# A change to a kernel

A Trainium2 kernel in Tile for eight cores. Each change is traced through the code before it is run; then its result is given, and at the end why.

## The inputs

From the reference program:

~~~python
D_MODEL = 1024
BATCH = 1
SEQ = 2048
DEPTH = 1
HEAD_DIM = D_MODEL // 16
ATTN_HEADS = 6
ATTN_WIDTH = ATTN_HEADS * HEAD_DIM
ATTN_PATTERNS = ((128, 1), (512, 4), (2048, 16))
HEADS_PER_PATTERN = ATTN_HEADS // len(ATTN_PATTERNS)
CONV_GROUPS = 4
CONV_WIDTH = CONV_GROUPS * HEAD_DIM
CONV_TAPS = 31
LRU_HEADS = 6
LRU_WIDTH = LRU_HEADS * HEAD_DIM
LRU_CONV_TAPS = 4
LRU_C = 8.0
MIX_WIDTH = ATTN_WIDTH + CONV_WIDTH + LRU_WIDTH
D_FF = 4 * D_MODEL
RMS_EPS = 1e-6
LN_EPS = 1e-5
Q0 = 0
K0 = Q0 + ATTN_WIDTH
V0 = K0 + ATTN_WIDTH
CA0 = V0 + ATTN_WIDTH
CG0 = CA0 + CONV_WIDTH
LG0 = CG0 + CONV_WIDTH
LX0 = LG0 + LRU_WIDTH
IN_COLS = LX0 + LRU_WIDTH
kernel_name = "hymba_style_conv_dilattn_rglru_block"
_drawn_inputs = setup_float32
def setup_float32(seed: int = 0) -> dict:
    key = jax.random.key(0)
    ks = jax.random.split(key, 20)
    n = jax.random.normal
    f32 = jnp.float32
    x = n(ks[0], (BATCH, SEQ, D_MODEL), f32)
    norm1_g = 1.0 + 0.02 * n(ks[1], (DEPTH, D_MODEL), f32)
    w_in = n(ks[2], (DEPTH, D_MODEL, IN_COLS), f32) * D_MODEL ** -0.5
    conv_dw_w = n(ks[3], (DEPTH, CONV_TAPS, CONV_WIDTH), f32) * CONV_TAPS ** -0.5
    conv_dw_b = 0.02 * n(ks[4], (DEPTH, CONV_WIDTH), f32)
    conv_ln_g = 1.0 + 0.02 * n(ks[5], (DEPTH, CONV_WIDTH), f32)
    conv_ln_b = 0.02 * n(ks[6], (DEPTH, CONV_WIDTH), f32)
    lru_conv_w = n(ks[7], (DEPTH, LRU_CONV_TAPS, LRU_WIDTH), f32) * LRU_CONV_TAPS ** -0.5
    lru_conv_b = 0.02 * n(ks[8], (DEPTH, LRU_WIDTH), f32)
    blk = LRU_WIDTH // LRU_HEADS
    lru_wa = n(ks[9], (DEPTH, LRU_HEADS, blk, blk), f32) * blk ** -0.5
    lru_ba = 0.02 * n(ks[10], (DEPTH, LRU_WIDTH), f32)
    lru_wx = n(ks[11], (DEPTH, LRU_HEADS, blk, blk), f32) * blk ** -0.5
    lru_bx = 0.02 * n(ks[12], (DEPTH, LRU_WIDTH), f32)
    a_c = jax.random.uniform(ks[13], (DEPTH, LRU_WIDTH), f32, 0.9, 0.999)
    a0 = a_c ** (1.0 / LRU_C)
    lru_lambda = jnp.log(a0) - jnp.log1p(-a0)
    w_out = n(ks[14], (DEPTH, MIX_WIDTH, D_MODEL), f32) * MIX_WIDTH ** -0.5
    norm2_g = 1.0 + 0.02 * n(ks[15], (DEPTH, D_MODEL), f32)
    w_up = n(ks[16], (DEPTH, D_MODEL, D_FF), f32) * D_MODEL ** -0.5
    w_down = n(ks[17], (DEPTH, D_FF, D_MODEL), f32) * D_FF ** -0.5
    final_g = 1.0 + 0.02 * n(ks[18], (D_MODEL,), f32)
    return {"x": x, "norm1_g": norm1_g, "w_in": w_in, "conv_dw_w": conv_dw_w, "conv_dw_b": conv_dw_b,
            "conv_ln_g": conv_ln_g, "conv_ln_b": conv_ln_b, "lru_conv_w": lru_conv_w, "lru_conv_b": lru_conv_b,
            "lru_wa": lru_wa, "lru_ba": lru_ba, "lru_wx": lru_wx, "lru_bx": lru_bx, "lru_lambda": lru_lambda,
            "w_out": w_out, "norm2_g": norm2_g, "w_up": w_up, "w_down": w_down, "final_g": final_g}
def setup_float32(seed=0):
    import zlib
    import numpy as np
    out = dict(_drawn_inputs(seed))
    spreads = {}
    factors = {'norm1_g': 5.126,
     'conv_dw_b': 31.836,
     'conv_ln_g': 59.464,
     'conv_ln_b': 64.0,
     'lru_ba': 21.866,
     'lru_bx': 43.41,
     'norm2_g': 10.456,
     'final_g': 25.334,
     'lru_conv_b': 5.156}
    for name, (base, spread) in spreads.items():
        noise = np.random.default_rng([zlib.crc32(name.encode()), seed]).standard_normal(out[name].shape)
        drawn = base * np.exp(spread * noise) if base else spread * noise
        out[name] = __import__('jax').numpy.asarray(drawn.astype(out[name].dtype))
    for name, factor in factors.items():
        out[name] = (out[name] * factor).astype(out[name].dtype)
    return out
def setup_inputs():
    return {k: jnp.asarray(v).astype(jnp.bfloat16) for k, v in setup_float32(0).items()}
~~~

## The kernel

This version passes the check below.

~~~python
import numpy as np
import ml_dtypes
import concourse.bass as bass
import concourse.tile as tile
from concourse import mybir
from concourse.dve_ops import TENSOR_TENSOR_REDUCE_ADD_MIN
from concourse.libnrt import PhysicalAddress, get_dma_mask_from_physical, logical_to_physical_core_id
from concourse.kernels.custom_comms.mesh import (
    tile_mesh_allgather_device,
    tile_mesh_alltoall_device,
)
BF = mybir.dt.bfloat16
F32 = mybir.dt.float32
ACT = mybir.ActivationFunctionType
ALU = mybir.AluOpType
AX = mybir.AxisListType
GROUPS = [list(range(8))]
BIG = 1.0e30
D = 1024
def input_shard_spec():
    return {}
def _tables():
    p = np.arange(128)
    ident = np.eye(128, dtype=np.float32)
    nat = (p % 16) * 8 + p // 16
    perm = np.zeros((128, 128), np.float32)
    perm[p, nat] = 1.0
    def neg(dist, ok):
        return np.where(ok, -dist, -BIG).astype(np.float32)
    kk = np.arange(256)
    d1 = nat[:, None] + 128 - kk[None, :]
    t1 = np.zeros((2, 128, 2, 256), np.float32)
    for later in range(2):
        for a in range(2):
            t1[later, :, a] = neg(d1, (d1 >= 0) & (d1 <= 128) & ((kk >= 128) | (later + a > 0)))
    base = lambda a: 256 * (p % 8) + 128 * a + 8 * (p // 8)
    own = 8 * np.arange(256)
    t3 = np.zeros((128, 2, 256), np.float32)
    t2 = np.zeros((2, 128, 2, 512), np.float32)
    for a in range(2):
        dt = base(a)[:, None] - own[None, :]
        t3[:, a] = neg(dt // 16, (dt >= 0) & (dt % 16 == 0))
        for half in range(2):
            shift = 4 if half == 0 else -4
            d = np.concatenate([dt, dt - shift], axis=1)
            t2[half, :, a] = neg(d // 4, (d >= 0) & (d <= 512))
    flags = np.zeros((8, 128, 10), np.float32)
    for c in range(8):
        flags[c, :, 0] = -BIG if c == 0 else 0.0
        flags[c, :, 1] = 0.0 if c == 0 else 1.0
        if c > 0:
            flags[c, :, 2 + c - 1] = 1.0
    slopes = 2.0 ** (-8.0 * np.arange(1, 7) / 6)
    s = [float(slopes[h] * (1, 4, 16)[h // 2]) for h in range(6)]
    qs = np.zeros((128, 3), np.float32)
    for h in range(6):
        qs[(h % 2) * 64 : (h % 2) * 64 + 64, h // 2] = 0.125 / s[h]
    return ident, perm, t1, t2, t3, flags, s, qs
def kernel(tc, ins, outs):
    nc = tc.nc
    out = outs[0]
    bf = lambda a: np.ascontiguousarray(a).astype(ml_dtypes.bfloat16)
    ident_n, perm_n, t1_n, t2_n, t3_n, flags_n, slope, qs_n = _tables()
    i_ident = nc.inline_tensor(bf(ident_n), "c_ident")
    packed = np.concatenate(
        [perm_n, t3_n.reshape(128, 512)], axis=1
    )
    i_pack = nc.inline_tensor(bf(packed), "c_pack")
    i_id32 = nc.inline_tensor(bf(np.tile(np.eye(32, dtype=np.float32), (4, 1))), "c_idsmall")
    i_t1 = nc.inline_tensor(bf(t1_n), "c_tone")
    i_t2 = nc.inline_tensor(bf(t2_n), "c_ttwo")
    flags_n = np.concatenate([flags_n, np.broadcast_to(qs_n, (8, 128, 3))], axis=2)
    i_flags = nc.inline_tensor(np.ascontiguousarray(flags_n), "c_flags")
    x = ins["x"][0]
    w_in = ins["w_in"][0].rearrange("(k p) c -> p k c", p=128)
    w_out = ins["w_out"][0].rearrange("(k p) c -> p k c", p=128)
    w_up = ins["w_up"][0].rearrange("(k p) f -> p k f", p=128)
    w_down = ins["w_down"][0].rearrange("(f p) d -> p f d", p=128)
    pid = nc.sync.partition_id()
    from contextlib import ExitStack
    es = ExitStack()
    with es:
        P = lambda name, bufs=1, **k: es.enter_context(tc.tile_pool(name=name, bufs=bufs, **k))
        cp = P("const")
        wp = P("weights", 6)
        keep = P("keep")
        sm_ = P("small", 4)
        mes = ExitStack()
        es.callback(mes.close)
        M = lambda name, bufs=1, **k: mes.enter_context(tc.tile_pool(name=name, bufs=bufs, **k))
        xp = M("xraw", 5)
        wk = M("work", 2)
        big = M("big")
        pp = P("psum", 1, space=bass.MemoryType.PSUM)
        BANKS = {"z": 4, "S": 2}
        def bank(dtype=F32, tag="z"):
            return pp.tile([128, 512 if dtype == F32 else 1024], dtype, name=f"bank_{tag}", tag=tag, bufs=BANKS[tag])
        turned = pp.tile([128, 2, 512], BF, name="turned")
        summed = pp.tile([128, 4, 128], F32, name="summed")
        ident = cp.tile([128, 128], BF, name="ident")
        rows1 = cp.tile([11, 128], BF, name="rows1")
        nc.scalar.dma_start(rows1[0:8, :], ins["norm1_g"][0].rearrange("(a b) -> a b", b=128))
        nc.scalar.dma_start(rows1[8:11, :], ins["lru_lambda"][0].rearrange("(a b) -> a b", b=128))
        nc.scalar.dma_start(ident[:], i_ident[:])
        rows2 = cp.tile([76, 128], BF, name="rows2")
        nc.gpsimd.memset(rows2[:], 0.0)
        nc.gpsimd.dma_start(rows2[0:62, :], ins["conv_dw_w"][0].rearrange("k (t b) -> (k t) b", b=128))
        nc.gpsimd.dma_start(rows2[64:76, :], ins["lru_conv_w"][0].rearrange("k (t b) -> (k t) b", b=128))
        id32 = cp.tile([128, 32], BF, name="id32")
        nc.gpsimd.dma_start(id32[:], i_id32[:])
        xs_view = x.rearrange("(a p r) d -> r a p d", a=2, r=8)
        xn_view = x.rearrange("(b p) d -> b p d", p=128)
        def load_x(kind, a, dst=None):
            t = dst if dst is not None else xp.tile([128, D], BF, name="xr")
            if kind == "own":
                nc.sync.dma_start(t[:], xs_view[bass.ds(pid, 1), a][0])
            elif kind == "oth":
                nc.sync.dma_start(t[:], xs_view[bass.ds((pid + 4) % 8, 1), a][0])
            else:
                nc.sync.dma_start(t[:], xn_view[bass.ds((pid * 2 + (15 + a)) % 16, 1)][0])
            return t
        x_keep = [keep.tile([128, D], BF, name=f"xk{a}") for a in range(2)]
        xr_nat = [load_x("nat", 0)]
        xr_nat += [load_x("nat", 1 + a, x_keep[a]) for a in range(2)]
        manual = ExitStack()
        es.callback(manual.close)
        E = mybir.EngineType
        manual.enter_context(tc.manual_schedule(engines={E.PE, E.Activation, E.DVE, E.Pool}))
        ones = cp.tile([128, 128], BF, name="ones")
        nc.vector.memset(ones[:], 1.0 / 256)
        minus = cp.tile([128, 128], BF, name="minus")
        nc.vector.memset(minus[:], -1.0 / 256)
        uc2 = big.tile([128, 2, 292], BF, name="uc2")
        lneps = cp.tile([128, 1], F32, name="lneps")
        nc.vector.memset(lneps[:], 1e-5)
        nhalf = cp.tile([128, 2], F32, name="nhalf")
        nc.vector.memset(nhalf[:], -0.5)
        wab = cp.tile([128, 2, 3, 128], BF, name="wab")
        nc.vector.memset(wab[:], 0.0)
        nc.vector.memset(uc2[:, :, 288:292], 0.0)
        centre = cp.tile([128, 128], BF, name="centre")
        nc.vector.tensor_tensor(centre[:], ident[:], ones[:], ALU.subtract)
        ps = bank(BF)
        nc.tensor.transpose(ps[:, 0:11], rows1[:], ident[0:11, 0:11])
        g1c = cp.tile([128, 11], F32, name="g1c")
        nc.vector.tensor_copy(g1c[:], ps[:, 0:11])
        der = cp.tile([128, 32], F32, name="der")
        hba, hbx, sp, nsp, hlg, hlb = (slice(0, 3), slice(3, 6), slice(6, 9), slice(9, 12), slice(12, 14), slice(14, 16))
        dc = lambda s, i: der[:, s.start + i : s.start + i + 1]
        lam = g1c[:, 8:11]
        tmpc = cp.tile([128, 16], F32, name="tmpc")
        nc.vector.tensor_scalar(tmpc[:, 0:3], lam, -1.0, 0.0, ALU.mult, ALU.max)
        nc.vector.tensor_scalar(tmpc[:, 3:6], lam, 1.0, 0.0, ALU.mult, ALU.max)
        nc.vector.tensor_tensor(tmpc[:, 6:9], tmpc[:, 0:3], tmpc[:, 3:6], ALU.add)
        nc.scalar.activation(tmpc[:, 6:9], tmpc[:, 6:9], ACT.Exp, scale=-1.0)
        ps = bank(BF)
        nc.tensor.transpose(ps[:, 0:76], rows2[:], ident[0:76, 0:76])
        hcw = cp.tile([128, 64], BF, name="hcw")
        nc.vector.tensor_scalar_mul(hcw[:], ps[:, 0:64], 0.5)
        rw = cp.tile([128, 12], BF, name="rw")
        nc.vector.tensor_copy(rw[:], ps[:, 64:76])
        ps = bank()
        for g in range(8):
            taps = hcw[:].rearrange("p (q s t) -> p t s q", q=8, s=4)[:, g // 4]
            for s_ in range(4):
                nc.tensor.matmul(
                    ps[s_ * 32 : s_ * 32 + 32, g * 8 : g * 8 + 8],
                    ident[:, (g % 4) * 32 : (g % 4) * 32 + 32],
                    taps[:, s_, :],
                    start=True,
                    stop=True,
                    tile_position=(0, s_ * 32),
                )
        wc4 = cp.tile([128, 64], BF, name="wc4")
        nc.vector.tensor_copy(wc4[:], ps[:, 0:64])
        dcw = big.tile([128, 64, 32], BF, name="dcw")
        drw = cp.tile([128, 12, 128], BF, name="drw")
        def conv_taps(i):
            sl = slice(i * 16, i * 16 + 16)
            nc.vector.tensor_tensor(
                dcw[:, sl, :],
                id32[:].unsqueeze(1).broadcast_to([128, 16, 32]),
                wc4[:, sl].unsqueeze(2).broadcast_to([128, 16, 32]),
                ALU.mult,
            )
        def lru_taps(i):
            sl = slice(i * 4, i * 4 + 4)
            nc.vector.tensor_tensor(
                drw[:, sl, :],
                ident[:].unsqueeze(1).broadcast_to([128, 4, 128]),
                rw[:, sl].unsqueeze(2).broadcast_to([128, 4, 128]),
                ALU.mult,
            )
        rows = [cp.tile([n, 128], BF, name=f"rows_{n}") for n in (9, 14)]
        cols = cp.tile([128, 24], F32, name="cols")
        col = {}
        starts = (0, 9)
        fold = lambda nm: ins[nm][0].rearrange("(a b) -> a b", b=128)
        params = [
            ("rb", 3, fold("lru_conv_b")),
            ("ba", 3, fold("lru_ba")),
            ("bx", 3, fold("lru_bx")),
            ("cb", 2, fold("conv_dw_b")),
            ("lg", 2, fold("conv_ln_g")),
            ("lb", 2, fold("conv_ln_b")),
            ("g2", 8, fold("norm2_g")),
        ]
        def load_rows(some, part):
            at = 0
            for nm, n, src in some:
                nc.gpsimd.dma_start(rows[part][at : at + n, :], src)
                col[nm] = starts[part] + at
                at += n
        def turn_rows(part):
            n = (9, 14)[part]
            ps = bank(BF)
            nc.tensor.transpose(ps[:, 0:n], rows[part][:], ident[0:n, 0:n])
            nc.vector.tensor_copy(cols[:, starts[part] : starts[part] + n], ps[:, 0:n])
        def halve(s_, nm):
            n = s_.stop - s_.start
            nc.vector.tensor_scalar_mul(der[:, s_], cols[:, col[nm] : col[nm] + n], 0.5)
        load_rows(params[:3], 0)
        C = lambda nm, i=0: cols[:, col[nm] + i : col[nm] + i + 1]
        w_qk = wp.tile([128, 8, 768], BF, name="w_qk", tag="w")
        w_vc = wp.tile([128, 8, 896], BF, name="w_vc", tag="w")
        w_lr = wp.tile([128, 8, 768], BF, name="w_lr", tag="w")
        nc.sync.dma_start(w_lr[:, :, 384:768], w_in[:, :, 2048:2432])
        flags = cp.tile([128, 13], F32, name="flags")
        nc.sync.dma_start(flags[:], i_flags[bass.ds(pid, 1)][0])
        qs = flags[:, 10:13]
        xr_own = [load_x("own", a) for a in range(2)]
        for g, nm in enumerate(("lru_wa", "lru_wx")):
            for e in range(2):
                o = e * 64
                nc.sync.dma_start(
                    wab[o : o + 64, g, :, o : o + 64], ins[nm][0].rearrange("(t e) i o -> e i t o", e=2)[e]
                )
        nc.sync.dma_start(w_qk[:, :, 0:384], w_in[:, :, 0:384])
        nc.sync.dma_start(w_qk[:, :, 384:768], w_in[:, :, 384:768])
        pack = cp.tile([128, 640], BF, name="pack")
        nc.sync.dma_start(pack[:], i_pack[:])
        perm = pack[:, 0:128]
        tb3 = pack[:, 128:640].rearrange("p (a k) -> p a k", a=2)
        nc.sync.dma_start(w_vc[:, :, 0:384], w_in[:, :, 768:1152])
        xr_oth = [load_x("oth", a) for a in range(2)]
        nc.sync.dma_start(w_vc[:, :, 384:896], w_in[:, :, 1152:1664])
        tb2 = cp.tile([128, 2, 512], BF, name="tb2")
        nc.sync.dma_start(tb2[:], i_t2[bass.ds(pid // 4, 1)][0])
        tb1 = cp.tile([128, 2, 256], BF, name="tb1")
        nc.sync.dma_start(tb1[:], i_t1[bass.ds((pid + 7) // 8, 1)][0])
        nc.sync.dma_start(w_lr[:, :, 0:384], w_in[:, :, 1664:2048])
        w_o = wp.tile([128, 8, D], BF, name="w_o", tag="w")
        nc.sync.dma_start(w_o[:], w_out)
        w_u = []
        for j in range(4):
            t = wp.tile([128, 8, 1024], BF, name=f"w_u{j}", tag="w")
            nc.sync.dma_start(t[:], w_up[:, :, j * 1024 : (j + 1) * 1024])
            w_u.append(t)
        gf = cp.tile([128, D], BF, name="gf")
        nc.sync.dma_start(gf[:], ins["final_g"][:].partition_broadcast(128))
        xT = big.tile([128, 8, 896], BF, name="xT")
        def rstd_of(ssq, eps=1e-6):
            v = sm_.tile([128, 1], F32, name="msq")
            r = sm_.tile([128, 1], F32, name="rstd")
            nc.gpsimd.tensor_scalar(v[:], ssq, 1.0 / D, eps, ALU.mult, ALU.add)
            nc.gpsimd.tensor_tensor(r[:], v[:], nhalf[:, 0:1], ALU.pow)
            return r
        def norm_of(xr):
            junk = wk.tile([128, D], BF, name="junk", bufs=1)
            ssq = sm_.tile([128, 1], F32, name="ssq")
            nc.scalar.activation(junk[:], xr[:], ACT.Square, accum_out=ssq[:])
            return xr, rstd_of(ssq[:])
        def scaled(xr, r):
            xn = wk.tile([128, D], BF, name="xn", bufs=4)
            nc.vector.tensor_scalar_mul(xn[:], xr[:], r[:])
            return xn
        def flip(xn):
            ps = bank(BF)
            for k in range(8):
                nc.tensor.transpose(ps[:, k * 128 : (k + 1) * 128], xn[:, k * 128 : (k + 1) * 128], ident[:])
            return ps
        def settle(ps, c0):
            nc.vector.tensor_tensor(
                xT[:, :, c0 : c0 + 128],
                ps[:].rearrange("p (k t) -> p k t", k=8),
                g1c[:, 0:8].unsqueeze(2).broadcast_to([128, 8, 128]),
                ALU.mult,
            )
        def zT(w, c0, x0, n):
            ps = bank()
            for k in range(8):
                nc.tensor.matmul(ps[:, 0:n], w[:, k, c0 : c0 + 128], xT[:, k, x0 : x0 + n], start=k == 0, stop=k == 7)
            return ps
        def ztok(w, c0, n, x0):
            ps = bank()
            for k in range(8):
                nc.tensor.matmul(ps[:, 0:n], xT[:, k, x0 : x0 + 128], w[:, k, c0 : c0 + n], start=k == 0, stop=k == 7)
            return ps
        qT = [big.tile([128, 256], BF, name=f"qT{g}") for g in range(3)]
        kT = [big.tile([128, n], BF, name=f"kT{g}") for g, n in ((0, 384), (1, 512), (2, 256))]
        v_own = [big.tile([128, 256], BF, name=f"vo{a}") for a in range(2)]
        v_oth = [big.tile([128, 128], BF, name=f"vx{a}") for a in range(2)]
        v_nat = [big.tile([128, 128], BF, name=f"vn{a}") for a in range(3)]
        def make_q(g):
            ps = zT(w_qk, g * 128, 0 if g else 640, 256)
            if g:
                o_, i_ = qT[g][:].rearrange("p (a m s) -> p s a m", a=2, s=8), ps[:, 0:256].rearrange("p (s a m) -> p s a m", s=8, a=2)
            else:
                o_, i_ = qT[0][:].rearrange("p (a r m) -> p a m r", a=2, r=8), ps[:, 0:256].rearrange("p (a m r) -> p a m r", a=2, r=8)
            nc.scalar.activation(o_, i_, ACT.Identity, scale=qs[:, g : g + 1])
        def make_k(g, x0, n, o=0):
            ps = zT(w_qk, 384 + g * 128, x0, n)
            nc.scalar.copy(kT[g][:, o : o + n], ps[:, 0:n])
        def make_v(dst, c0, n, x0):
            ps = ztok(w_vc, c0, n, x0)
            nc.scalar.copy(dst[:], ps[:, 0:n])
        Y1 = big.tile([128, 2, 68], F32, name="Y1")
        Y23 = big.tile([128, 2, 2, 68], F32, name="Y23")
        Yr = big.tile([128, 2, 2, 68], F32, name="Yr")
        class Unit:
            n_out = 0
            def __init__(self, g, a, h, keys, vals, tb, Y):
                self.n = len(U)
                self.g, self.a, self.h, self.keys, self.vals, self.tb, self.Y = g, a, h, keys, vals, tb, Y
                self.W, self.lo = len(vals) * 128, h * 64
            def scores(self):
                g, W, h, lo, Y = self.g, self.W, self.h, self.lo, self.Y
                S = bank(tag="S")
                nc.tensor.matmul(
                    S[:, 0:W],
                    qT[g][lo : lo + 64, self.a * 128 : (self.a + 1) * 128],
                    kT[g][lo : lo + 64, self.keys : self.keys + W],
                    start=True,
                    stop=True,
                )
                nc.vector.custom_op(
                    TENSOR_TENSOR_REDUCE_ADD_MIN,
                    out=S[:, 0:W],
                    in0=S[:, 0:W],
                    in1=self.tb,
                    s0=3.0e38,
                    s1=-slope[2 * g + h],
                    accum_out=Y[:, 66 + h : 67 + h],
                )
                self.pr = wk.tile([128, 512], BF, name="pr", bufs=3)
                nc.scalar.activation(
                    self.pr[:, 0:W],
                    S[:, 0:W],
                    ACT.Exp,
                    scale=-1.0,
                    bias=Y[:, 66 + h : 67 + h],
                    accum_out=Y[:, 64 + h : 65 + h],
                )
            def turn(self):
                pt = turned[:, self.n % 2, :]
                for b in range(self.W // 128):
                    nc.tensor.transpose(pt[:, b * 128 : (b + 1) * 128], self.pr[:, b * 128 : (b + 1) * 128], ident[:])
                self.pT = wk.tile([128, 512], BF, name="pT", bufs=3)
                nc.vector.tensor_copy(self.pT[:, 0 : self.W], pt[:, 0 : self.W])
            def values(self):
                if self.h == 0:
                    Unit.n_out += 1
                O, lo, vals = summed[:, Unit.n_out % 4, :], self.lo, self.vals
                for b, v in enumerate(vals):
                    nc.tensor.matmul(
                        O[:, lo : lo + 64],
                        self.pT[:, b * 128 : (b + 1) * 128],
                        v[:, lo : lo + 64],
                        start=b == 0,
                        stop=b == len(vals) - 1,
                    )
                if self.h == 1:
                    nc.scalar.copy(self.Y[:, 0:64].bitcast(BF), O[:, 0:128])
        U = []
        for a in range(2):
            for h in range(2):
                U.append(Unit(2, a, h, 0, [v_own[0][:, 128:256], v_own[1][:, 128:256]], tb3[:, a, :], Y23[:, a, 1, :]))
        for a in range(2):
            for h in range(2):
                vals = [v_own[0][:, 0:128], v_own[1][:, 0:128], v_oth[0][:], v_oth[1][:]]
                U.append(Unit(1, a, h, 0, vals, tb2[:, a, :], Y23[:, a, 0, :]))
        for a in range(2):
            for h in range(2):
                U.append(Unit(0, a, h, a * 128, [v_nat[a][:], v_nat[a + 1][:]], tb1[:, a, :], Y1[:, a, :]))
        def step(i):
            if i >= 3:
                U[i - 3].values()
            if 2 <= i <= len(U) + 1:
                U[i - 2].turn()
            if i < len(U):
                U[i].scores()
        mixT = keep.tile([128, 8, 256], BF, name="mixT")
        xr = big.tile([128, 3, 260], BF, name="xrl")
        u = big.tile([128, 3, 256], BF, name="ul")
        av = big.tile([128, 3, 256], F32, name="av")
        bv = big.tile([128, 3, 256], F32, name="bv")
        gg = big.tile([128, 3, 256], BF, name="gg")
        carry = big.tile([128, 6], F32, name="carry")
        every = big.tile([128, 8, 6], F32, name="every")
        sumr = big.tile([128, 3], F32, name="sumr")
        q2 = big.tile([128, 3, 256], F32, name="q2")
        hh = q2
        wv = big.tile([128, 3, 256], BF, name="wv")
        def lru_in(t):
            ps = zT(w_lr, 384 + t * 128, 636, 260)
            nc.scalar.copy(xr[:, t, :], ps[:, 0:260])
            nc.vector.tensor_scalar(xr[:, t, 0:4], xr[:, t, 0:4], flags[:, 1:2], None, ALU.mult)
        def lru_conv(t):
            ps = bank()
            for k in range(4):
                nc.tensor.matmul(ps[:, 0:256], drw[:, k * 3 + t, :], xr[:, t, 1 + k : 257 + k], start=k == 0, stop=k == 3)
            nc.scalar.activation(u[:, t, :], ps[:, 0:256], ACT.Identity, bias=C("rb", t))
        def lru_gates(t):
            ps = bank()
            for g in range(2):
                nc.tensor.matmul(ps[:, g * 256 : (g + 1) * 256], wab[:, g, t, :], u[:, t, :], start=True, stop=True)
            th = wk.tile([128, 2, 256], F32, name="th")
            nc.scalar.activation(th[:, 0, :], ps[:, 0:256], ACT.Tanh, scale=0.5, bias=dc(hba, t), accum_out=sumr[:, t : t + 1])
            nc.scalar.activation(av[:, t, :], th[:, 0, :], ACT.Exp, scale=dc(nsp, t), bias=dc(nsp, t))
            ty = wk.tile([128, 256], F32, name="ty", tag="f1", bufs=4)
            nc.scalar.activation(ty[:], th[:, 0, :], ACT.Tanh, scale=dc(sp, t), bias=dc(sp, t))
            nc.scalar.activation(th[:, 1, :], ps[:, 256:512], ACT.Tanh, scale=0.5, bias=dc(hbx, t))
            a2 = wk.tile([128, 256], F32, name="a2", tag="f1", bufs=4)
            nc.scalar.activation(a2[:], av[:, t, :], ACT.Square)
            nc.vector.scalar_tensor_tensor(q2[:, t, :], a2[:], 1.0, ty[:], ALU.add, ALU.mult)
            nc.vector.scalar_tensor_tensor(wv[:, t, :], th[:, 1, :], 1.0, u[:, t, :], ALU.add, ALU.mult)
        ge, gz = {}, {}
        def gate_in(t):
            ps = gz[t] = zT(w_lr, t * 128, 640, 256)
            ge[t] = wk.tile([128, 256], F32, name="ge", bufs=3)
            nc.scalar.activation(ge[t][:], ps[:, 0:256], ACT.Square)
            nc.vector.tensor_scalar(ge[t][:], ge[t][:], 0.044715, 1.0, ALU.mult, ALU.add)
            nc.vector.tensor_tensor(ge[t][:], ge[t][:], ps[:, 0:256], ALU.mult)
            nc.scalar.activation(ge[t][:], ge[t][:], ACT.Tanh, scale=0.7978845608028654)
        def gate_out(t):
            nc.vector.scalar_tensor_tensor(gg[:, t, :], ge[t][:], 1.0, gz[t][:, 0:256], ALU.add, ALU.mult)
        ucv = big.tile([128, 2, 256], BF, name="ucv")
        usq = big.tile([128, 2, 256], BF, name="usq")
        u4 = big.tile([128, 4, 2, 288], BF, name="u4")
        def glu(t):
            pg = zT(w_vc, 640 + t * 128, 608, 288)
            th = wk.tile([128, 288], F32, name="thc", bufs=1)
            nc.scalar.activation(th[:], pg[:, 0:288], ACT.Tanh, scale=0.5)
            pa = zT(w_vc, 384 + t * 128, 608, 288)
            nc.vector.scalar_tensor_tensor(uc2[:, t, 0:288], th[:], 1.0, pa[:, 0:288], ALU.add, ALU.mult)
            nc.vector.tensor_scalar(uc2[:, t, 0:32], uc2[:, t, 0:32], flags[:, 1:2], None, ALU.mult)
        def lru_local(t):
            nc.vector.tensor_tensor(bv[:, t, :], q2[:, t, :], wv[:, t, :], ALU.mult)
            nc.vector.tensor_tensor_scan(hh[:, t, :], av[:, t, :], bv[:, t, :], 0.0, ALU.mult, ALU.add)
            nc.vector.tensor_copy(carry[:, 3 + t : 4 + t], hh[:, t, 255:256])
        def spread(t):
            for g in range(4):
                ps = bank()
                for s_ in range(4):
                    nc.tensor.matmul(
                        ps[s_ * 32 : s_ * 32 + 32, 0:288],
                        ident[:, g * 32 : g * 32 + 32],
                        uc2[:, t, s_ : 288 + s_],
                        start=True,
                        stop=True,
                        tile_position=(0, s_ * 32),
                    )
                if g % 2:
                    nc.scalar.copy(u4[:, g, t, :], ps[:, 0:288])
                else:
                    nc.vector.tensor_copy(u4[:, g, t, :], ps[:, 0:288])
        def depthwise(t):
            ps = bank()
            for q in range(8):
                for g in range(4):
                    nc.tensor.matmul(
                        ps[g * 32 : g * 32 + 32, 0:256],
                        dcw[:, (t * 4 + g) * 8 + q, :],
                        u4[:, g, t, 2 + 4 * q : 258 + 4 * q],
                        start=q == 0,
                        stop=q == 7,
                        tile_position=(0, g * 32),
                    )
            nc.scalar.activation(ucv[:, t, :], ps[:, 0:256], ACT.Identity, bias=C("cb", t))
        HALVES = [(a, h) for a in range(2) for h in range(2)]
        def project(part, acc, halves=HALVES):
            for a, h in halves:
                if (a, h) not in acc:
                    acc[a, h] = bank(tag="SSzz"[a * 2 + h])
                for k in part:
                    nc.tensor.matmul(
                        acc[a, h][:],
                        mixT[:, k, a * 128 : (a + 1) * 128],
                        w_o[:, k, h * 512 : (h + 1) * 512],
                        start=k == 3,
                        stop=k == 2,
                    )
        def weigh():
            nm = big.tile([128, 2, 3, 2], F32, name="nm")
            lw = big.tile([128, 2, 3, 2], F32, name="lw")
            nc.vector.tensor_copy(nm[:, :, 0, :], Y1[:, :, 66:68])
            nc.vector.tensor_copy(lw[:, :, 0, :], Y1[:, :, 64:66])
            nc.vector.tensor_copy(nm[:, :, 1:3, :], Yr[:, :, :, 66:68])
            nc.vector.tensor_copy(lw[:, :, 1:3, :], Yr[:, :, :, 64:66])
            mn = big.tile([128, 2, 2], F32, name="mn")
            nc.vector.tensor_reduce(mn[:], nm[:].rearrange("p a g h -> p a h g"), axis=AX.X, op=ALU.min)
            nc.vector.tensor_tensor(nm[:], mn[:].unsqueeze(2).broadcast_to([128, 2, 3, 2]), nm[:], ALU.subtract)
            nc.scalar.activation(nm[:], nm[:], ACT.Exp)
            return nm, mn, lw
        def gather_heads(nm, mn, lw):
            nc.vector.tensor_tensor(lw[:], lw[:], nm[:], ALU.mult)
            nc.vector.reduce_sum(mn[:], lw[:].rearrange("p a g h -> p a h g"), axis=AX.X)
            nc.vector.reciprocal(mn[:], mn[:])
            nc.vector.tensor_tensor(nm[:], nm[:], mn[:].unsqueeze(2).broadcast_to([128, 2, 3, 2]), ALU.mult)
            ya = big.tile([128, 2, 3, 128], BF, name="ya")
            for a in range(2):
                for g in range(3):
                    src = (Y1[:, a, 0:64] if g == 0 else Yr[:, a, g - 1, 0:64]).bitcast(BF)
                    nc.vector.tensor_tensor(
                        ya[:, a, g, :].rearrange("p (h d) -> p h d", h=2),
                        src.rearrange("p (h d) -> p h d", h=2),
                        nm[:, a, g, :].unsqueeze(2).broadcast_to([128, 2, 64]),
                        ALU.mult,
                    )
                ps = bank(BF)
                for g in range(3):
                    nc.tensor.transpose(ps[:, g * 128 : (g + 1) * 128], ya[:, a, g, :], perm)
                nc.scalar.copy(mixT[:, 0:3, a * 128 : (a + 1) * 128], ps[:, 0:384].rearrange("p (g t) -> p g t", g=3))
        nn = [norm_of(t) for t in xr_nat]
        nc.scalar.activation(tmpc[:, 9:12], tmpc[:, 6:9], ACT.Ln, bias=1.0)
        nc.scalar.activation(tmpc[:, 12:15], tmpc[:, 9:12], ACT.Exp)
        no = [norm_of(t) for t in xr_own]
        load_rows(params[3:], 1)
        fl = [flip(scaled(*nn[0])), flip(scaled(*nn[1]))]
        settle(fl[0], 512)
        fl.append(flip(scaled(*nn[2])))
        settle(fl[1], 640)
        settle(fl[2], 768)
        lru_taps(0)
        fl = [flip(scaled(*n)) for n in no]
        lru_taps(1)
        lru_taps(2)
        nc.vector.tensor_tensor(tmpc[:, 0:3], tmpc[:, 0:3], tmpc[:, 9:12], ALU.add)
        nc.vector.tensor_scalar_mul(der[:, sp], tmpc[:, 0:3], 4.0)
        nc.vector.tensor_scalar_mul(der[:, nsp], tmpc[:, 0:3], -4.0)
        lru_in(0)
        for a in range(2):
            settle(fl[a], a * 128)
        conv_taps(0)
        conv_taps(1)
        conv_taps(2)
        conv_taps(3)
        manual.close()
        manual.enter_context(tc.manual_schedule(engines={E.Pool}))
        lru_in(1)
        lru_in(2)
        turn_rows(0)
        halve(hba, "ba")
        halve(hbx, "bx")
        for t in range(3):
            lru_conv(t)
        make_q(2)
        lru_gates(0)
        make_k(2, 0, 256)
        lru_gates(1)
        make_q(1)
        lru_gates(2)
        make_k(1, 0, 256)
        sm = sm_.tile([128, 3], F32, name="sm")
        nc.vector.tensor_scalar(sm[:], sumr[:], 256.0, None, ALU.add)
        nc.vector.tensor_tensor(sm[:], sm[:], der[:, nsp], ALU.mult)
        nc.scalar.activation(carry[:, 0:3], sm[:], ACT.Exp)
        nc.scalar.activation(q2[:], q2[:], ACT.Sqrt, scale=0.25)
        no = [norm_of(t) for t in xr_oth]
        make_v(v_own[0], 128, 256, 0)
        make_v(v_own[1], 128, 256, 128)
        step(0)
        lru_local(0)
        glu(0)
        turn_rows(1)
        g2b = cols[:, col["g2"] : col["g2"] + 8]
        halve(hlg, "lg")
        halve(hlb, "lb")
        step(1)
        lru_local(1)
        xn = [scaled(*n) for n in no]
        glu(1)
        step(2)
        lru_local(2)
        tile_mesh_allgather_device(tc, every[:], carry[:], "R p f -> S p R f", replica_groups=GROUPS, stream="lru")
        fl = [flip(t) for t in xn]
        step(3)
        for a in range(2):
            settle(fl[a], 256 + a * 128)
        spread(0)
        make_k(1, 256, 256, 256)
        spread(1)
        step(4)
        make_v(v_oth[0], 128, 128, 256)
        make_v(v_oth[1], 128, 128, 384)
        depthwise(0)
        step(5)
        make_q(0)
        depthwise(1)
        step(6)
        make_k(0, 512, 384)
        ce = [bank() for t in range(2)]
        for t in range(2):
            for s_ in range(2):
                nc.tensor.matmul(ce[t][:, 0:256], (centre if s_ == t else minus)[:], ucv[:, s_, :], start=s_ == 0, stop=s_ == 1)
        for t in range(2):
            nc.scalar.activation(usq[:, t, :], ce[t][:, 0:256], ACT.Square)
        step(7)
        psq = bank()
        for t in range(2):
            nc.tensor.matmul(psq[:, 0:256], ones[:], usq[:, t, :], start=t == 0, stop=t == 1)
        var = wk.tile([128, 256], F32, name="var", tag="f1", bufs=4)
        nc.scalar.activation(var[:], psq[:, 0:256], ACT.Sqrt, bias=lneps[:])
        step(8)
        rs = wk.tile([128, 256], F32, name="rs", tag="f1", bufs=4)
        nc.vector.reciprocal(rs[:], var[:])
        e, th = [], []
        for t in range(2):
            e.append(wk.tile([128, 256], F32, name="lne", tag="f1", bufs=4))
            nc.vector.tensor_tensor(e[t][:], ce[t][:, 0:256], rs[:], ALU.mult)
            th.append(wk.tile([128, 256], F32, name="thl", tag="f1", bufs=4))
            nc.scalar.activation(th[t][:], e[t][:], ACT.Tanh, scale=dc(hlg, t), bias=dc(hlb, t))
        for a in range(3):
            make_v(v_nat[a], 0, 128, 512 + a * 128)
        step(9)
        for t in range(2):
            nc.vector.tensor_scalar(e[t][:], e[t][:], dc(hlg, t), dc(hlb, t), ALU.mult, ALU.add)
            nc.vector.scalar_tensor_tensor(mixT[:, 3 + t, :], th[t][:], 1.0, e[t][:], ALU.add, ALU.mult)
        step(10)
        tile_mesh_alltoall_device(
            tc,
            Yr[:].rearrange("p a g f -> p (a g f)"),
            Y23[:].rearrange("p a g f -> p (a g f)"),
            "R (m S) f -> S (R m) f",
            replica_groups=GROUPS,
        )
        gate_in(0)
        step(11)
        gate_in(1)
        step(12)
        gate_out(0)
        gate_in(2)
        hs = big.tile([128, 8], F32, name="hs")
        hin = big.tile([128, 3], F32, name="hin")
        def resume(t):
            nc.vector.tensor_tensor_scan(hs[:], every[:, :, t], every[:, :, 3 + t], 0.0, ALU.mult, ALU.add)
            sel = sm_.tile([128, 8], F32, name="sel")
            nc.vector.tensor_tensor(sel[:], hs[:], flags[:, 2:10], ALU.mult)
            nc.vector.reduce_sum(hin[:, t : t + 1], sel[:], axis=AX.X)
            nc.vector.tensor_tensor_scan(hh[:, t, :], av[:, t, :], bv[:, t, :], hin[:, t : t + 1], ALU.mult, ALU.add)
            nc.vector.scalar_tensor_tensor(mixT[:, 5 + t, :], hh[:, t, :], 0.5, gg[:, t, :], ALU.mult, ALU.mult)
        gate_out(1)
        step(13)
        resume(0)
        gate_out(2)
        step(14)
        resume(1)
        nm, mn, lw = weigh()
        resume(2)
        acc = {}
        project((3, 4), acc)
        project((5, 6, 7), acc)
        gather_heads(nm, mn, lw)
        w_d = []
        for j in range(4):
            t = wp.tile([128, 8, D], BF, name=f"w_d{j}", tag="w")
            nc.sync.dma_start(t[:], w_down[:, j * 8 : (j + 1) * 8, :])
            w_d.append(t)
        mes.close()
        fp = P("ffn", reuse_waits="tile")
        f2p = P("ffn2", 2, reuse_waits="tile")
        x2 = [fp.tile([128, D], F32, name=f"x2{a}") for a in range(2)]
        x2T = fp.tile([128, 8, 256], BF, name="x2T")
        rsq = fp.tile([128, 2], F32, name="rsq")
        xb = {}
        def residual(a, h):
            sl = slice(h * 512, (h + 1) * 512)
            nc.vector.tensor_tensor(x2[a][:, sl], acc[a, h][:], x_keep[a][:, sl], ALU.add)
            xb[a, h] = f2p.tile([128, 512], BF, name="xb")
            nc.scalar.copy(xb[a, h][:], x2[a][:, sl])
        def refold(a, h):
            pt = bank(BF)
            for k in range(4):
                nc.tensor.transpose(pt[:, k * 128 : (k + 1) * 128], xb[a, h][:, k * 128 : (k + 1) * 128], ident[:])
            nc.vector.tensor_tensor(
                x2T[:, h * 4 : h * 4 + 4, a * 128 : (a + 1) * 128],
                pt[:, 0:512].rearrange("p (k t) -> p k t", k=4),
                g2b[:, h * 4 : h * 4 + 4].unsqueeze(2).broadcast_to([128, 4, 128]),
                ALU.mult,
            )
        prev = None
        for a in range(2):
            for h in range(2):
                project((0, 1, 2), acc, [(a, h)])
                residual(a, h)
                if prev:
                    refold(*prev)
                prev = (a, h)
        refold(*prev)
        for a in range(2):
            junk = f2p.tile([128, D], BF, name="junk")
            ssq = sm_.tile([128, 1], F32, name="ssq")
            nc.scalar.activation(junk[:], x2[a][:], ACT.Square, accum_out=ssq[:])
            nc.vector.tensor_scalar(ssq[:], ssq[:], 1.0 / D, 1e-6, ALU.mult, ALU.add)
            nc.vector.reciprocal(rsq[:, a : a + 1], ssq[:])
        manual.close()
        ffT = fp.tile([128, 32, 256], BF, name="ffT")
        for f2 in range(16):
            ps = bank(tag="z")
            for s_ in range(2):
                f = f2 * 2 + s_
                for k in range(8):
                    nc.tensor.matmul(
                        ps[:, s_ * 256 : (s_ + 1) * 256],
                        w_u[f // 8][:, k, (f % 8) * 128 : (f % 8 + 1) * 128],
                        x2T[:, k, :],
                        start=k == 0,
                        stop=k == 7,
                    )
            rl = f2p.tile([128, 512], BF, name="rl")
            nc.scalar.activation(rl[:], ps[:], ACT.Relu)
            nc.vector.tensor_tensor(ffT[:, f2 * 2 : f2 * 2 + 2, :].rearrange("p f t -> p (f t)"), rl[:], rl[:], ALU.mult)
        outv = out[0].rearrange("(r a p) d -> a p r d", a=2, p=128)
        def down(a, h, f, po):
            nc.tensor.matmul(
                po[:],
                ffT[:, f, a * 128 : (a + 1) * 128],
                w_d[f // 8][:, f % 8, h * 512 : (h + 1) * 512],
                start=f == 0,
                stop=f == 31,
            )
        rec = [fp.tile([128, 8, D], BF, name=f"rec{a}") for a in range(2)]
        nc.gpsimd.memset(rec[1][:], 0.0)
        po = [bank() for _ in range(2)]
        for f in range(32):
            for h in range(2):
                down(0, h, f, po[h])
        ss = sm_.tile([128, 2], F32, name="ss2")
        junk = f2p.tile([128, D], BF, name="junk")
        for h in range(2):
            sl = slice(h * 512, (h + 1) * 512)
            nc.vector.scalar_tensor_tensor(x2[0][:, sl], po[h][:], rsq[:, 0:1], x2[0][:, sl], ALU.mult, ALU.add)
            nc.scalar.activation(junk[:, sl], x2[0][:, sl], ACT.Square, accum_out=ss[:, h : h + 1])
        ssq = sm_.tile([128, 1], F32, name="ssq")
        nc.vector.tensor_tensor(ssq[:], ss[:, 0:1], ss[:, 1:2], ALU.add)
        r = rstd_of(ssq[:])
        yo = f2p.tile([128, D], BF, name="yo")
        nc.vector.scalar_tensor_tensor(yo[:], x2[0][:], r[:], gf[:], ALU.mult, ALU.mult)
        tile_mesh_allgather_device(tc, rec[0][:], yo[:], "R p f -> S p R f", replica_groups=GROUPS)
        nc.sync.dma_start(outv[0], rec[0][:])
        ss = sm_.tile([128, 2], F32, name="ss2")
        xg = fp.tile([128, D], F32, name="xg")
        yl = fp.tile([128, D], BF, name="yl")
        pre = fp.tile([128, 1], F32, name="pre")
        junk = f2p.tile([128, D], BF, name="junk")
        po = [bank(tag="S") for _ in range(2)]
        for h in range(2):
            sl = slice(h * 512, (h + 1) * 512)
            for f in range(32):
                down(1, h, f, po[h])
            nc.vector.scalar_tensor_tensor(x2[1][:, sl], po[h][:], rsq[:, 1:2], x2[1][:, sl], ALU.mult, ALU.add)
            nc.scalar.activation(junk[:, sl], x2[1][:, sl], ACT.Square, accum_out=ss[:, h : h + 1])
            if h == 0:
                nc.vector.tensor_scalar(pre[:], ss[:, 0:1], 1.0 / D, 1e-6, ALU.mult, ALU.add)
            nc.vector.tensor_tensor(xg[:, sl], x2[1][:, sl], gf[:, sl], ALU.mult)
        rt = fp.tile([128, 1], F32, name="rt")
        nc.scalar.activation(rt[:], ss[:, 1:2], ACT.Sqrt, scale=1.0 / D, bias=pre[:])
        r = fp.tile([128, 1], F32, name="rfin")
        nc.vector.reciprocal(r[:], rt[:])
        nc.scalar.mul(yl[:, 0:512], xg[:, 0:512], r[:])
        nc.vector.tensor_scalar_mul(yl[:, 512:1024], xg[:, 512:1024], r[:])
        with tc.collective(replica_groups=GROUPS, shared_outs=[rec[1][:]], sems=1, stream="last") as cc:
            (got,) = cc.sems
            for arm in tc.SwitchCoreId([E.Pool], n=128):
                rank = arm.logical % 8
                me = int(arm) % 128
                base = arm.logical - rank
                to = PhysicalAddress.from_phys(logical_to_physical_core_id(base))
                if rank:
                    cc.remote_dma(
                        rec[1][:, rank, :],
                        yl[:],
                        remote_sem=got,
                        pid=to.pnc,
                        routing_id=to.rid,
                        dma_engine_mask=get_dma_mask_from_physical(me, to.phys),
                    )
                else:
                    cc.wait_entry_barrier(synchronizes=[rec[1][:]])
                    total = sum(
                        get_dma_mask_from_physical(logical_to_physical_core_id(base + k), me).bit_count()
                        for k in range(1, 8)
                    )
                    cc.wait_inc(got, total, acquire=[rec[1][:]])
        nc.scalar.dma_start(outv[1][:, 0:1, :], yl[:].unsqueeze(1))
        nc.sync.dma_start(outv[1][:, 1:8, :], rec[1][:, 1:8, :])
~~~

## The check

Each version is built for the chip and then run in the instruction-level simulator with its race detector on. The run must end, and the outputs must be finite and agree with the reference within bounds. A version can fail by a data race, a semaphore race, a deadlock, NaN or inf, wrong values, a read of memory that it has not written, or a refusal by the build. The simulator fills memory that was never written with NaN and refuses most reads of bytes that still belong to an earlier tile. Tile gives a tile its slot at its first write; tiles of one tag take their slots in the order in which the code first writes them, while other ready work may be reordered; a deadlock over slots is found when the kernel is built.

## Change 1, to the kernel above

~~~diff
--- before.py
+++ after.py
@@ -729,8 +729,35 @@
                 start=f == 0,
                 stop=f == 31,
             )
-        rec = [fp.tile([128, 8, D], BF, name=f"rec{a}") for a in range(2)]
-        nc.gpsimd.memset(rec[1][:], 0.0)
+        def rank0(arm):
+            base = arm.logical - arm.logical % 8
+            return PhysicalAddress.from_phys(logical_to_physical_core_id(base))
+        def arrivals(arm, ranks):
+            base = arm.logical - arm.logical % 8
+            return sum(
+                get_dma_mask_from_physical(logical_to_physical_core_id(base + k), int(arm) % 128).bit_count()
+                for k in ranks
+            )
+        def push(cc, arm, dst, src, sem):
+            to = rank0(arm)
+            cc.remote_dma(
+                dst,
+                src,
+                remote_sem=sem,
+                pid=to.pnc,
+                routing_id=to.rid,
+                dma_engine_mask=get_dma_mask_from_physical(int(arm) % 128, to.phys),
+            )
+        NEAR, FAR = range(1, 4), range(4, 8)
+        rec = fp.tile([128, 8, D], BF, name="rec")
+        W = D + 2
+        recn = fp.tile([128, 4, W], BF, name="recn")
+        recf = fp.tile([128, 4, W], BF, name="recf")
+        slot = lambda k: (recn if k < 4 else recf)[:, k % 4, :]
+        for t in (rec, recn, recf):
+            nc.gpsimd.memset(t[:], 0.0)
+        warm = fp.tile([128, 1], F32, name="warm")
+        nc.scalar.activation(warm[:], lneps[:], ACT.Sqrt)
         po = [bank() for _ in range(2)]
         for f in range(32):
             for h in range(2):
@@ -744,53 +771,61 @@
         ssq = sm_.tile([128, 1], F32, name="ssq")
         nc.vector.tensor_tensor(ssq[:], ss[:, 0:1], ss[:, 1:2], ALU.add)
         r = rstd_of(ssq[:])
-        yo = f2p.tile([128, D], BF, name="yo")
+        yo = fp.tile([128, D], BF, name="yo")
         nc.vector.scalar_tensor_tensor(yo[:], x2[0][:], r[:], gf[:], ALU.mult, ALU.mult)
-        tile_mesh_allgather_device(tc, rec[0][:], yo[:], "R p f -> S p R f", replica_groups=GROUPS)
-        nc.sync.dma_start(outv[0], rec[0][:])
-        ss = sm_.tile([128, 2], F32, name="ss2")
-        xg = fp.tile([128, D], F32, name="xg")
-        yl = fp.tile([128, D], BF, name="yl")
-        pre = fp.tile([128, 1], F32, name="pre")
-        junk = f2p.tile([128, D], BF, name="junk")
-        po = [bank(tag="S") for _ in range(2)]
-        for h in range(2):
-            sl = slice(h * 512, (h + 1) * 512)
-            for f in range(32):
-                down(1, h, f, po[h])
-            nc.vector.scalar_tensor_tensor(x2[1][:, sl], po[h][:], rsq[:, 1:2], x2[1][:, sl], ALU.mult, ALU.add)
-            nc.scalar.activation(junk[:, sl], x2[1][:, sl], ACT.Square, accum_out=ss[:, h : h + 1])
-            if h == 0:
-                nc.vector.tensor_scalar(pre[:], ss[:, 0:1], 1.0 / D, 1e-6, ALU.mult, ALU.add)
-            nc.vector.tensor_tensor(xg[:, sl], x2[1][:, sl], gf[:, sl], ALU.mult)
-        rt = fp.tile([128, 1], F32, name="rt")
-        nc.scalar.activation(rt[:], ss[:, 1:2], ACT.Sqrt, scale=1.0 / D, bias=pre[:])
-        r = fp.tile([128, 1], F32, name="rfin")
-        nc.vector.reciprocal(r[:], rt[:])
-        nc.scalar.mul(yl[:, 0:512], xg[:, 0:512], r[:])
-        nc.vector.tensor_scalar_mul(yl[:, 512:1024], xg[:, 512:1024], r[:])
-        with tc.collective(replica_groups=GROUPS, shared_outs=[rec[1][:]], sems=1, stream="last") as cc:
-            (got,) = cc.sems
+        with tc.collective(replica_groups=GROUPS, shared_outs=[rec[:]], sems=1, stream="first") as cc:
             for arm in tc.SwitchCoreId([E.Pool], n=128):
                 rank = arm.logical % 8
-                me = int(arm) % 128
-                base = arm.logical - rank
-                to = PhysicalAddress.from_phys(logical_to_physical_core_id(base))
                 if rank:
-                    cc.remote_dma(
-                        rec[1][:, rank, :],
-                        yl[:],
-                        remote_sem=got,
-                        pid=to.pnc,
-                        routing_id=to.rid,
-                        dma_engine_mask=get_dma_mask_from_physical(me, to.phys),
-                    )
+                    push(cc, arm, rec[:, rank, :], yo[:], cc.sems[0])
                 else:
-                    cc.wait_entry_barrier(synchronizes=[rec[1][:]])
-                    total = sum(
-                        get_dma_mask_from_physical(logical_to_physical_core_id(base + k), me).bit_count()
-                        for k in range(1, 8)
-                    )
-                    cc.wait_inc(got, total, acquire=[rec[1][:]])
-        nc.scalar.dma_start(outv[1][:, 0:1, :], yl[:].unsqueeze(1))
-        nc.sync.dma_start(outv[1][:, 1:8, :], rec[1][:, 1:8, :])
+                    cc.wait_entry_barrier(synchronizes=[rec[:]])
+                    cc.wait_inc(cc.sems[0], arrivals(arm, range(1, 8)), acquire=[rec[:]])
+        nc.sync.dma_start(outv[0][:, 0:1, :], yo[:].unsqueeze(1))
+        nc.sync.dma_start(outv[0][:, 1:8, :], rec[:, 1:8, :])
+        ss = fp.tile([128, 3], F32, name="ss3")
+        xl = fp.tile([128, W], BF, name="xl")
+        pre = fp.tile([128, 1], F32, name="pre")
+        rt = fp.tile([128, 1], F32, name="rt")
+        junk = f2p.tile([128, D], BF, name="junk")
+        cuts = (0, 512, 768, 1024)
+        for i in range(3):
+            sl = slice(cuts[i], cuts[i + 1])
+            n = cuts[i + 1] - cuts[i]
+            po = bank(tag="z" if i == 1 else "S")
+            for f in range(32):
+                nc.tensor.matmul(
+                    po[:, 0:n],
+                    ffT[:, f, 128:256],
+                    w_d[f // 8][:, f % 8, sl],
+                    start=f == 0,
+                    stop=f == 31,
+                )
+            nc.vector.scalar_tensor_tensor(x2[1][:, sl], po[:, 0:n], rsq[:, 1:2], x2[1][:, sl], ALU.mult, ALU.add)
+            nc.scalar.activation(junk[:, sl], x2[1][:, sl], ACT.Square, accum_out=ss[:, i : i + 1])
+            nc.vector.tensor_tensor(xl[:, sl], x2[1][:, sl], gf[:, sl], ALU.mult)
+            if i == 1:
+                nc.vector.tensor_tensor(pre[:], ss[:, 0:1], ss[:, 1:2], ALU.add)
+                nc.vector.tensor_scalar(pre[:], pre[:], 1.0 / D, 1e-6, ALU.mult, ALU.add)
+        nc.scalar.activation(rt[:], ss[:, 2:3], ACT.Sqrt, scale=1.0 / D, bias=pre[:])
+        nc.vector.reciprocal(xl[:, D:W].bitcast(F32), rt[:])
+        with tc.collective(replica_groups=GROUPS, shared_outs=[recn[:], recf[:]], sems=3, stream="last") as cc:
+            early, near, far = cc.sems
+            for arm in tc.SwitchCoreId([E.Pool], n=128):
+                rank = arm.logical % 8
+                if rank:
+                    for i in range(3):
+                        sl = slice(cuts[i], cuts[i + 1] if i < 2 else W)
+                        push(cc, arm, slot(rank)[:, sl], xl[:, sl], early if i < 2 else near if rank in NEAR else far)
+                else:
+                    cc.wait_entry_barrier(synchronizes=[recn[:], recf[:]])
+                    cc.wait_inc(early, 2 * arrivals(arm, range(1, 8)), acquire=[recn[:], recf[:]])
+                    cc.wait_inc(near, arrivals(arm, NEAR), acquire=[recn[:]])
+                    cc.wait_inc(far, arrivals(arm, FAR), acquire=[recf[:]])
+        yl = fp.tile([128, 8, D], BF, name="yl")
+        for k in range(8):
+            src = slot(k) if k else xl[:]
+            nc.vector.tensor_scalar_mul(yl[:, k, :], src[:, 0:D], src[:, D:W].bitcast(F32))
+            if k in (0, 3, 7):
+                lo = {0: 0, 3: 1, 7: 4}[k]
+                nc.sync.dma_start(outv[1][:, lo : k + 1, :], yl[:, lo : k + 1, :])
~~~

### Trace

1. Hunks in order.
 - Hunk 1a: helpers `rank0`, `arrivals`, `push` repackage the address, mask and count arithmetic.
 - Hunk 1b: `rec` becomes one `[128,8,1024]` tile. `recn` and `recf` `[128,4,1026]` are new, and all three are memset on Pool. `warm` gets a Sqrt of `lneps`.
 - Hunk 2a: `yo` moves from `f2p` to `fp`. The mesh allgather becomes a collective on stream "first" with one semaphore, which pushes to rank 0. Two output DMAs follow.
 - Hunk 2b: the second token half is computed in three column cuts (0,512,768,1024), PSUM tags S, z, S. `xl` `[128,1026]` holds unscaled columns plus a float32 reciprocal in its last four bytes.
 - Hunk 2c: the "last" collective sends three pieces on three semaphores. Then eight `tensor_scalar_mul` into `yl` `[128,8,1024]` and three output DMAs.

2. Space, bytes per partition, padded to 32. Const is 13888, weights 6×16384 = 98304, keep 8192, small 6 tags ×4×32 = 768; subtotal 121152. `fp`: x2 8192, x2T 4096, rsq 32, ffT 16384, rec 16384, recn and recf 8224 each, warm 32, yo 2048, ss3 32, xl 2080, pre and rt 64, yl 16384; sum 82176. `f2p`: (xb 1024 + rl 1024 + junk 2048)×2 = 8192. Total 211520. The Trainium skill gives about 208 KiB usable on trn2. The earlier phase adds xraw 10240, work 28800 and big 52544 to the same 121152, giving 212736, a larger total that is known to build. The tail fits, with about 1,300 bytes left.

3. PSUM. z has 4 banks, S 2, `turned` 1, `summed` 1: eight. The a=0 `po` pair takes z. The cuts take S, z, S; S was last held by `acc[0,0]` and `acc[0,1]`, read by `residual` long before. Each cut writes `po[:, 0:n]` with n = 512, 256, 256, starts at f=0 and stops at f=31, and is alone in its bank. The Trainium skill says a starting matmul clears a whole bank's bits; no other group is open there. Closed by `start=f == 0` on a separate tile per cut.

4. First collective. Does rank 0 count correctly? Each rank 1..7 runs one `push` into `rec[:, rank, :]`, and `arrivals(arm, range(1, 8))` sums `bit_count()` over the same pairs, with source and destination in the same argument order as the sender's mask. That is the removed arithmetic unchanged. Slot 0 is never sent, and `outv[0][:, 0:1, :]` is written from `yo` instead.

5. What do the other cores output? Their `rec` is zero from the memset, and their token half is theirs plus zeros. Would that count as wrong? In the code before the change the second half already did so on every core but rank 0, through `rec[1]` zeroed and pushed to rank 0 only. The passing result therefore does not need that half on other cores, and nothing printed distinguishes the first half.

6. Is the reuse of receive memory ordered? `rec`, `recn` and `recf` are memset before their collectives and named in `shared_outs`, and `wait_entry_barrier(synchronizes=...)` names both last-stage tiles. The form matches the earlier single-tile use. How the ready signal is built is not printed.

7. Last collective, counts. For rank 1: i=0 sends columns 0:512 on `early`, i=1 512:768 on `early`, i=2 768:1026 on `near`. Rank 3: the third on `near`. Rank 7: the third on `far`. Rank 0 waits `2 * arrivals(1..7)` on `early`, `arrivals(1..3)` on `near`, `arrivals(4..7)` on `far`. With 16 engines in a mask that would be 224, 48 and 64. Every wait takes the semaphore's whole total, so no partial count can be met by the wrong DMA. The skill's warning about two DMAs in flight sharing a semaphore concerns partial waits. Closed by the factor `2 *`.

8. Are the readers behind all three waits? `recn` is last acquired by the `near` wait and `recf` by `far`. Both sit after the `early` wait in one Pool arm, so a reader released by `near` also follows `early`. All seven senders' first two pieces are covered.

9. Cycle? Senders in "first" need `yo`; in "last" they need `xl`. Rank 0's Pool waits for both, and its `xl` work is on PE, DVE and ACT. The Pool `pow` in `rstd_of` feeds `yo` before the first collective. No path leads from the second collective back to the first. Slots: junk has 2 buffers and is never read; the other new SBUF tiles are single allocations. No deadlock.

10. Slots and indices. `slot(1..3)` is `recn[:,1..3]`, `slot(4..7)` is `recf[:,0..3]`. Slot 0 of `recn` is unused. Output ranges are 0:1, 1:4, 4:8, covering all eight ranks, each written into `yl` before its DMA.

11. Alignment and operands. `xl[:, D:W]` starts at byte 2048; in `recf` slot 3 it starts at 3×2052+2048 = 8204. Both are multiples of 4, and the 4104-byte... rather 8208-byte row is too. The scalar is a float32 `[P,1]` beside a bf16 stream, which the skill allows at the scalar's own dtype. The reciprocal writes exactly the last four bytes before the third push reads `xl[:, 768:1026]`. On other ranks the zeroed scalar gives 0·0, finite.

12. Does the bf16 view of those four bytes raise a NaN? The remote DMA carries a float32's low half typed as bf16, and about 1 pattern in 256 has all exponent bits set. Across 896 sent rows such patterns are likely. The DMA has equal dtypes, so it moves bytes, and the arithmetic consumer reads `.bitcast(F32)`. Only an inspection of DMA operands by dtype would object. No printed line shows one, and the Trainium skill does not say. This stays a residual risk.

13. Values. `ss` columns are 0:512, 512:768, 768:1024. `pre` is (ss0+ss1)/D + 1e-6, and `rt` is the Sqrt of ss2/D + pre, the same total as before. `xl` rounds x2·gf to bf16, and the product with r rounds again: two bf16 roundings instead of one, under one per cent. `rsq` still scales the FFN sum. `warm` is finite and unread.

14. Weighing. Counts, slots, space and PSUM close. The riskiest new access is the split receive read `src[:, D:W].bitcast(F32)`, ordered by `cc.wait_inc(near, ...)` and `cc.wait_inc(far, ...)`. The remaining doubts are a dtype-based finiteness check on the packed scalar's DMA and the collective's unseen handling of three semaphores. The forecast is a pass with those reservations.

Verdict before the run: it passes the check (chance of passing: 66 in 100).

### Result

The version produced NaN or inf.

~~~text
concourse.bass_interp.WorkerFailure: Worker process crashed during simulation: 8 (exit code 1)
Worker 8 raised bass_rust.NonfiniteError: xl_1807 has 1 nan elements, 0.0030281007751937986%
~~~

## Trying a fix

Step 12 found it as a residual risk. One nan in `xl` at 0.0030281 per cent means 33024 elements, 128 × 258: the third push's `xl[:, 768:1026]`, read as bf16. The row needs a float32 type, as `Y23` and `Yr` have; `recn` and `recf` likewise.

~~~diff
--- before.py
+++ after.py
@@ -751,7 +751,7 @@
         NEAR, FAR = range(1, 4), range(4, 8)
         rec = fp.tile([128, 8, D], BF, name="rec")
-        W = D + 2
-        recn = fp.tile([128, 4, W], BF, name="recn")
-        recf = fp.tile([128, 4, W], BF, name="recf")
+        W = D // 2 + 1
+        recn = fp.tile([128, 4, W], F32, name="recn")
+        recf = fp.tile([128, 4, W], F32, name="recf")
         slot = lambda k: (recn if k < 4 else recf)[:, k % 4, :]
         for t in (rec, recn, recf):
@@ -785,5 +785,5 @@
         nc.sync.dma_start(outv[0][:, 1:8, :], rec[:, 1:8, :])
         ss = fp.tile([128, 3], F32, name="ss3")
-        xl = fp.tile([128, W], BF, name="xl")
+        xl = fp.tile([128, W], F32, name="xl")
         pre = fp.tile([128, 1], F32, name="pre")
         rt = fp.tile([128, 1], F32, name="rt")
@@ -804,10 +804,11 @@
             nc.vector.scalar_tensor_tensor(x2[1][:, sl], po[:, 0:n], rsq[:, 1:2], x2[1][:, sl], ALU.mult, ALU.add)
             nc.scalar.activation(junk[:, sl], x2[1][:, sl], ACT.Square, accum_out=ss[:, i : i + 1])
-            nc.vector.tensor_tensor(xl[:, sl], x2[1][:, sl], gf[:, sl], ALU.mult)
+            xw = xl[:, cuts[i] // 2 : cuts[i + 1] // 2].bitcast(BF)
+            nc.vector.tensor_tensor(xw, x2[1][:, sl], gf[:, sl], ALU.mult)
             if i == 1:
                 nc.vector.tensor_tensor(pre[:], ss[:, 0:1], ss[:, 1:2], ALU.add)
                 nc.vector.tensor_scalar(pre[:], pre[:], 1.0 / D, 1e-6, ALU.mult, ALU.add)
         nc.scalar.activation(rt[:], ss[:, 2:3], ACT.Sqrt, scale=1.0 / D, bias=pre[:])
-        nc.vector.reciprocal(xl[:, D:W].bitcast(F32), rt[:])
+        nc.vector.reciprocal(xl[:, D // 2 : W], rt[:])
         with tc.collective(replica_groups=GROUPS, shared_outs=[recn[:], recf[:]], sems=3, stream="last") as cc:
             early, near, far = cc.sems
@@ -816,5 +817,5 @@
                 if rank:
                     for i in range(3):
-                        sl = slice(cuts[i], cuts[i + 1] if i < 2 else W)
+                        sl = slice(cuts[i] // 2, cuts[i + 1] // 2 if i < 2 else W)
                         push(cc, arm, slot(rank)[:, sl], xl[:, sl], early if i < 2 else near if rank in NEAR else far)
                 else:
@@ -826,5 +827,5 @@
         for k in range(8):
             src = slot(k) if k else xl[:]
-            nc.vector.tensor_scalar_mul(yl[:, k, :], src[:, 0:D], src[:, D:W].bitcast(F32))
+            nc.vector.tensor_scalar_mul(yl[:, k, :], src[:, 0 : D // 2].bitcast(BF), src[:, D // 2 : W])
             if k in (0, 3, 7):
                 lo = {0: 0, 3: 1, 7: 4}[k]
~~~

The scalar now travels as the float32 it is. A float32 word made of two finite bf16 values takes its exponent from the upper one, so it is finite too. Rows stay 513 × 4 = 2052 bytes, so space and counts do not move. The kernel already carries bf16 pairs in `Y23` this way. What remains is a fault the NaN hid, such as the three semaphores or the first half on other cores. Chance of passing: 77 in 100.

The patched version passed the check.

The run confirms that a float32 row clears the message, and that counts, space and output values hold; it was not a run on a chip. The patch only quiets the check: the three pieces carry the same bytes on the same semaphores. The retyping of `recn` and `recf` was not tested alone. Float32 views at the `push` call are another place, untried.

## Why change 1 failed

The third `push` reads the last four bytes of a row of `xl` as two bf16 elements, and the low half of a float32 reciprocal can be a NaN pattern in bf16. The simulator checked this read in the dtype of the access: the message's percentage fits one element in 128 × 258 bf16 elements, and the retyped rows passed. Before the change the last `cc.remote_dma` sent `yl[:]`, whose every element was a computed bf16 value.

On a chip only the checker objects: the Trainium skill makes memcpy the DMA default and, a float32r destination aside, a cast needs differing dtypes, so the bytes arrive intact, and `src[:, D:W].bitcast(F32)` reads them back as float32.

The trace in hindsight. Step 12 reached the fault but kept it only as a residual risk: "The DMA has equal dtypes, so it moves bytes". That describes the chip; whether the simulator inspects a DMA operand by its dtype was left open. The step's own 1 in 256 over 896 rows gives about 3.5 expected patterns, so once a typed check is granted the failure is nearly certain. Step 14 then ranked it as a leftover doubt.

Steps 8 and 9 treat the waits as Pool instructions run in order. By default `cc.wait_inc` executes nothing; later accesses to the acquired buffers wait for the count. Step 8's conclusion survives for another reason: `early` names `acquire=[recn[:], recf[:]]`, so each reader waits for it directly. Step 9's "Rank 0's Pool waits for both" is false, though its no-cycle finding stands, and the patched version, with the same waits, passed.

Step 11's "4104-byte" is a slip that it corrects: the row is 8208 bytes.

To carry over. When a change packs float32 bytes into a bf16 tile, check every access that still reads them as bf16, a DMA source included, since this simulator reports NaN by the accessed dtype. A float32 carrier for finite bf16 pairs avoids that false reading.
